# A change to a kernel

A Trainium2 kernel in raw Bass. Each change is traced through the code before it is run; then its result is given, and at the end why.

## The inputs

From the reference program:

~~~python
D_MODEL = 1024
BATCH = 1
SEQ = 256
DEPTH = 2
CHUNK = 64
Q_BLOCK = 128
ROPE_THETA = 500000.0
NORM_EPS = 1e-6
N_MIXERS = 2
DA_HEADS = 8
DA_HEAD_DIM = D_MODEL // (2 * DA_HEADS)
DA_ROT = DA_HEAD_DIM // 4
MLA_HEADS = 16
MLA_Q_RANK = 384
MLA_KV_RANK = 256
MLA_NOPE = 64
MLA_ROPE = 32
MLA_V = 64
FFN_HIDDEN = 2816
CONV_WIDTH = 3
N_DA_LAYERS = (DEPTH + N_MIXERS - 1) // N_MIXERS
N_MLA_LAYERS = DEPTH // N_MIXERS
N_CONV_LAYERS = (DEPTH + N_MIXERS - 1) // N_MIXERS
N_ATTN_LAYERS = DEPTH // N_MIXERS
N_HEADS = 16
N_KV_HEADS = 4
HEAD_DIM = D_MODEL // N_HEADS
GROUP = N_HEADS // N_KV_HEADS
WINDOW = 128
BLOCK = 128
NEG_INF = -1e30
N_BUCKETS = 32
MAX_DISTANCE = 128
PEER_HEADS = 8
N_KEYS = 128
N_EXPERTS = N_KEYS * N_KEYS
PEER_TOPK = 16
QUERY_DIM = 256
SUB_DIM = QUERY_DIM // 2
PEER_CHUNK = 128
RMS_EPS = 1e-6
_drawn_inputs = setup_inputs
def setup_inputs(seed=0):
    out = dict(first_inputs(seed))
    for name, value in second_inputs(seed + 1).items():
        if name != "x":
            out[name + "_2"] = value
    return out
def setup_inputs(seed=0):
    import zlib
    import numpy as np
    out = dict(_drawn_inputs(seed))
    spreads = {}
    factors = {'attn_norm_g': 2.85,
     'ffn_norm_g': 4.421,
     'da_subln_g': 4.836,
     'mla_q_norm_g': 8.0,
     'mla_kv_norm_g': 8.0,
     'ffn_conv_b': 4.578,
     'final_norm_g': 4.127,
     'attn_norm_g_2': 8.0,
     'attn_sink_2': 8.0,
     'rel_bias_2': 8.0,
     'ffn_norm_g_2': 8.0,
     'peer_w_q_2': 3.814,
     'peer_subkeys_2': 3.816,
     'peer_u_2': 4.225,
     'peer_v_2': 3.794,
     'final_norm_g_2': 2.879}
    for name, (base, spread) in spreads.items():
        noise = np.random.default_rng([zlib.crc32(name.encode()), seed]).standard_normal(out[name].shape)
        drawn = base * np.exp(spread * noise) if base else spread * noise
        out[name] = __import__('jax').numpy.asarray(drawn.astype(out[name].dtype))
    for name, factor in factors.items():
        out[name] = (out[name] * factor).astype(out[name].dtype)
    return out
~~~

## The kernel

This version passes the check below. Parts that the changes do not touch are left out, as marked.

~~~python
from contextlib import ExitStack
import numpy as np
import concourse.bass as bass
from concourse import mybir
ALU = mybir.AluOpType
ACT = mybir.ActivationFunctionType
AX = mybir.AxisListType
F32 = mybir.dt.float32
F32R = mybir.dt.float32r
U32 = mybir.dt.uint32
P = 128
T = 256
TT = T // P
D = 1024
KD = D // P
# ... lines 16 to 18 left out
DA_H, DA_DH, DA_ROT = 8, 64, 16
LAMBDA_INIT = 0.8 - 0.6 * float(np.exp(-0.3 * 0))
# ... lines 21 to 34 left out
def shape_constants():
# ... lines 36 to 50 left out
    large = exact + (np.log(nf / np.float32(exact)) / np.float32(np.log(MAX_DISTANCE / exact))
                     * np.float32(half - exact)).astype(np.int32)
# ... lines 53 to 64 left out
G_ATTN, G_FFN = 0, 2 * KD
# ... lines 66 to 84 left out
IN_X = TT * D // T
def program(nc, I, consts, hot, laid_columns, laid_rows, out):
# ... lines 87 to 134 left out
    with ExitStack() as ctx:
# ... lines 136 to 147 left out
        X = sb("X", [P, TT, D])
# ... lines 149 to 167 left out
        small = sb("small", [P, 256])
# ... lines 169 to 172 left out
        aside = nc.dram_tensor("x_aside", [P, TT, D], F32, kind="Internal").ap()
# ... lines 174 to 190 left out
        def lead_row(layer, j):
# ... lines 192 to 196 left out
            if j < KEPT:
                return X[:, (j - KEPT + IN_X) // 4, (j - KEPT + IN_X) % 4 * T:((j - KEPT + IN_X) % 4 + 1) * T]
            return gl[:, j % 2, :]
        sems = {}
        def S(name):
            if name not in sems:
                sems[name] = ctx.enter_context(nc.semaphore(name))
            return sems[name]
        raw_in = [S(f"raw_in{i}") for i in range(RING)]
        hi_made, lo_made, split_used = S("hi_made"), S("lo_made"), S("split_used")
        params_in = S("params_in")
        aux_full = S("aux_full")
        x_new = S("x_new")
        sq_made, ms_made, rt_made, xs_made, part_summed = S("sq_made"), S("ms_made"), S("rt_made"), S("xs_made"), S("part_summed")
        xt_hi, xt_lo = S("xt_hi"), S("xt_lo")
        XS = view(30720, TT, D)
        lamv = view(1024, 4, DA_DH)
        lamp = view(1024 + 256, 2, DA_DH)
# ... lines 215 to 217 left out
        fing = view(26000, D)
        lam_sum = small[:, 0:2]
        lamt = small[:, 240:248]
        neg_lam = small[:, 4:5]
        ss = small[:, 8:16]
        rstd = small[:, 16:24]
        sinks = small[:, 24:40]
        neg_sinks = small[:, 40:56]
        subg = small[:, 56:57]
        nmax = small[:, 64:96].rearrange("p (s t) -> p s t", t=TT)
        twice = small[:, 96:128].rearrange("p (s t) -> p s t", t=TT)
        den = small[:, 96:128]
        rden = small[:, 128:160].rearrange("p (s t) -> p s t", t=TT)
        sink_e = small[:, 160:192]
        sst = small[:, 192:208]
        rst = small[:, 208:224]
        rst_root = small[:, 64:80]
        sy, ms2, rt2, rs2, tmp2 = (small[:, 192:196], small[:, 196:198], small[:, 198:200], small[:, 200:202],
                                   small[:, 202:204])
        junk, junk2 = view(20480, TT, D), view(22528, TT, D)
        minus1 = small[:, 6:7]
        class Att:
            pass
        da = Att()
        da.name, da.nsub, da.nheads, da.e = "da", 2 * DA_H, DA_H, 2 * DA_DH
        da.scale = DA_DH ** -0.5
        da.nqt, da.nkt, da.rows = DA_H, DA_H, P
        qkv = view(0, TT, 3 * D)
        da.qsrc = lambda t, j: qkv[:, t, j * P:(j + 1) * P]
        da.ksrc = lambda t, j: qkv[:, t, D + j * P:D + (j + 1) * P]
        vda = view(24576, TT, DA_H, 2 * DA_DH + 1)
        da.v = lambda t, h: vda[:, t, h, :]
        da.qT, da.kT = view(6144, DA_H, T), [view(8192, DA_H, T), view(10240, DA_H, T)]
        da.S, da.PT = view(12288, 16, 384), view(18432, 4, 384)
        da.O = qkv[:, :, 0:D]
        da.place = lambda s: (s // 2, s // 2, s % 2)
        da.sq = view(19968, TT, D // 2)
        da.hb, da.otmp = view(21504, 5, 384), view(24064, TT, P)
        da.tmp = view(20992, 2, TT, 16, DA_ROT // 2)
        mla = Att()
        mla.name, mla.nsub, mla.nheads, mla.e = "mla", MLA_H, MLA_H, MLA_V
        mla.scale = MLA_DQK ** -0.5
# ... lines 260 to 268 left out
        mla.S, mla.PT = view(17728, 16, 384), view(23872, 8, 384)
        mla.O = view(4416, TT, D)
# ... lines 271 to 277 left out
        gqa.scale = GQA_DH ** -0.5
# ... lines 279 to 287 left out
        gqa.S, gqa.PT = view(7168, 16, 512), view(23552, 4, 512)
        gqa.O = gqkv[:, :, 0:D]
# ... lines 290 to 336 left out
        for name, kcs in (("n0", 8), ("oda", 8), ("n1", 8), ("n2", 8), ("mcq", 3), ("mck", 2), ("omla", 8), ("n3", 8),
# ... lines 338 to 341 left out
        for i, (name, adds, j) in enumerate((("n0", 0, 0), ("n1", 4, 0), ("n2", 8, 1), ("n3", 12, 1), ("f0", 16, 2), ("n4", 20, 2),
                                             ("n5", 24, 3), ("n6", 28, 4), ("n7", 32, 4), ("f1", 36, 5))):
            norms[name] = (i, adds, j)
        BEHIND = ("n0", "n2", "n6")
# ... lines 346 to 350 left out
        N_PARAMS = 7
# ... lines 352 to 357 left out
        def _(pe):
# ... lines 359 to 427 left out
            def wide(name, ah, al, kcs, within={}):
# ... lines 429 to 468 left out
                for h in range(2):
                    acc_free[G0 + h] = [(x_new, xadds[name] + 3 + h)]
# ... lines 471 to 482 left out
            def norm(name):
                base, kcs = xt[name]
                b = [aux((name, j), [(xt_lo, base + 2 * j + 2)]) for j in range(4)]
                adds = norms[name][1]
                src = X if name in BEHIND else XS
                for t in range(TT):
                    if name not in BEHIND:
                        pe.wait_ge(xs_made, 4 * norms[name][2] + 2 * t + 2)
                    elif adds:
                        pe.wait_ge(x_new, adds - 3 + 2 * t + 1)
                    else:
                        pe.wait_ge(S(f"x_in{t}"), 16)
                    for k in range(KD):
                        c = ((k % 2) * 2 + t) * P
                        i = pe.transpose(PS[:, b[k // 2], c:c + P], src[:, t, k * P:(k + 1) * P], ident)
                        if t and k % 2:
                            i.then_inc(aux_full, 1)
                fresh[0] = base
# ... lines 501 to 504 left out
            def attention(a, groups):
# ... lines 506 to 513 left out
                def pair(j):
# ... lines 515 to 517 left out
                    for t in range(TT):
# ... lines 519 to 522 left out
                        elif j < a.nkt:
# ... lines 524 to 562 left out
                def step(s, paired=False):
# ... lines 564 to 569 left out
                    if s == 7:
# ... lines 571 to 574 left out
                        if a is da:
                            pe.wait_ge(S("copied_act"), 6)
                            pe.wait_ge(S("copied_dve"), 6)
                    if s >= 7:
                        values(s - 7)
                    elif paired:
# ... lines 581 to 590 left out
            def peer(layer):
# ... lines 592 to 595 left out
                def hidden(i, ex=0, exa=0):
# ... lines 597 to 600 left out
                    elif layer:
# ... lines 602 to 643 left out
                for h in range(2):
                    acc_free[G0 + h] = [(x_new, xadds[f"peer{layer}"] + 3 + h)]
            def routing(layer):
# ... lines 647 to 691 left out
                n0 = len(aux_free)
                def batch(b, first=False):
                    bk = 4 + (n0 + b) % 4
# ... lines 695 to 711 left out
                aux_at[(wq, "dense")] = n0
            tcopy = (S("copied_act"), S("copied_dve"))
# ... lines 714 to 723 left out
            norm("n0")
# ... lines 725 to 727 left out
            pe.wait_ge(params_in, 16 * N_PARAMS)
# ... lines 729 to 749 left out
            def ffn(layer, nm):
                norm(nm)
# ... lines 752 to 770 left out
            norm("n2")
# ... lines 772 to 788 left out
            norm("n4")
# ... lines 790 to 796 left out
            for layer in range(2):
                if layer:
                    norm("n6")
# ... lines 800 to 814 left out
                norm("n7" if layer else "n5")
# ... lines 816 to 818 left out
        def _(act):
# ... lines 820 to 824 left out
                    act.wait_ge(split_used, B - RING + 1 + ex)
                cp.activation(hi[:, s, 0:size], raw[:, s, 0:size], ACT.Copy).then_inc(hi_made, 1)
            nxt = [0]
            def splits_to(B):
                while nxt[0] < B:
                    split(nxt[0], sizes.get(nxt[0], BLK))
                    nxt[0] += 1
            def turned(name, gain, first=0, ks=None):
                base, kcs = xt[name]
                for k in range(kcs) if ks is None else ks:
                    if k % 2 == 0:
                        act.wait_ge(aux_full, aux_at[(name, k // 2)])
                        b = aux_bank[(name, k // 2)]
                    sc = 1.0 if gain is None else (pT[:, gain + k:gain + k + 1] if isinstance(gain, int) else gain)
                    cp.activation(xh[:, first + k, :], PS[:, b, (k % 2) * T:(k % 2 + 1) * T], ACT.Copy,
                                  scale=sc).then_inc(xt_hi, 1)
            def norm(name, gain=None):
                i, adds, j = norms[name]
                def scale(t):
                    act.wait_ge(S("rstd_made"), 2 * i + t + 1)
                    cp.activation(XS[:, t, 512:D], X[:, t, 512:D], ACT.Copy, scale=rstd[:, t:t + 1]).then_inc(xs_made, 1)
                def root(t):
# ... lines 847 to 865 stand in the diff
                        root(0)
# ... lines 867 to 874 stand in the diff
                if whole:
# ... lines 876 to 881 stand in the diff
                    act.wait_ge(ms_made, 2 * i + 2 * t + 2)
                    cp.activation(rt2[:, t:t + 1], ms2[:, t:t + 1], ACT.Sqrt).then_inc(rt_made, 1)
                def scale(t):
                    act.wait_ge(S("rstd_made"), 2 * i + t + 1)
                    cp.activation(XS[:, t, 512:D], XS[:, t, 512:D], ACT.Copy, scale=rs2[:, t:t + 1]).then_inc(xs_made, 1)
                cp.activation(small[:, 58:59], ss[:, 4:5], ACT.Sqrt)
                for q, (t, w) in enumerate(quarters):
                    act.wait_ge(x_new, norms["f0"][1] - 3 + q)
                    cp.activation(junk[:, t, w], X[:, t, w], ACT.Square, scale=D ** -0.5,
                                  accum_out=ss[:, q:q + 1]).then_inc(sq_made, 1)
                    act.wait_ge(S("y_made"), q + 1)
                    cp.activation(junk2[:, t, w], XS[:, t, w], ACT.Square, scale=D ** -0.5,
                                  accum_out=sy[:, q:q + 1]).then_inc(sq_made, 1)
                    if q == 1:
                        root_both(0)
                scale(0)
                root_both(1)
                scale(1)
                turned("n4", gain)
                for t in range(TT):
                    cp.activation(ss[:, 6 + t:7 + t], ss[:, 4 + t:5 + t], ACT.Sqrt).then_inc(rt_made, 1)
            def rows_copy(name, g, G0, size, dst, bank_ex=0, ex=0):
                cp.copy(dst(0), PS[:, 2 * (G0 % 2), 0:size]).then_inc(S("copied_act"), 1)
            def attention(a):
                nm = a.name
                w_all = P * len(a.blocks)
                def soft(s):
# ... lines 909 to 911 left out
                    for t, c, w in a.segs:
                        cp.activation(a.hb[:, s % 5, c:c + w], a.S[:, s, c:c + w], ACT.Exp, scale=-2.0,
                                      bias=twice[:, s, t:t + 1]).then_inc(S(f"{nm}_guess_made"), 1)
                    act.wait_ge(S(f"{nm}_guess_made"), 2 * s + 2)
                    for t, c, w in a.segs:
                        cp.activation(a.S[:, s, c:c + w], a.S[:, s, c:c + w], ACT.Tanh, scale=-1.0,
                                      bias=nmax[:, s, t:t + 1]).then_inc(S(f"{nm}_tanh_made"), 1)
                def probs(s):
# ... lines 920 to 922 left out
                    cp.activation(a.PT[:, s % a.ring, 0:w_all], PS[:, aux_bank[(nm, "p", s)], 0:w_all], ACT.Square,
                                  scale=0.5, bias=minus1).then_inc(S(f"{nm}_pT_made"), 1)
# ... lines 925 to 928 left out
                def step(s, between=None):
                    for j in new_pairs(a, s) if s < a.nsub else ():
# ... lines 931 to 933 left out
                        cp.activation(a.qT[0:a.rows, j, :], PS[0:a.rows, aux_bank[(nm, "qk", j)], 0:T], ACT.Copy,
                                      scale=a.scale / 4).then_inc(S(f"{nm}_qT_made"), 1)
                    if between:
                        between()
                    if s == 0:
                        cp.activation(small[:, 58:59], ss[:, 4:5], ACT.Exp, scale=0.0)
# ... lines 940 to 943 left out
                    if a is da and s == a.nsub + 1:
                        cp.activation(small[:, 58:59], ss[:, 4:5], ACT.Sqrt)
                    if a is da and s in (a.nsub + 5, a.nsub + 7):
                        splits_to(plan["da_wo"][0] + (s - a.nsub - 3) // 2)
                    if a is da and s % 2 == 0 and 0 <= s - 10 < a.nsub:
                        h = (s - 10) // 2
                        act.wait_ge(S("da_o_read"), 2 * h + 2)
                        for t in range(TT):
                            cp.activation(da.sq[:, t, h % 4 * a.e:(h % 4 + 1) * a.e], da.O[:, t, h * a.e:(h + 1) * a.e], ACT.Square,
                                          accum_out=sst[:, t * DA_H + h:t * DA_H + h + 1]).then_inc(S("da_sq_made"), 1)
# ... lines 954 to 956 left out
                    if a is gqa and s == a.nsub + 2:
                        act.wait_ge(S("sink_recip"), 1)
                        cp.activation(sink_e, sink_e, ACT.Square, scale=2.0, bias=minus1).then_inc(S("sink_exp"), 1)
                def rest(first):
                    for s in range(first, a.nsub + (11 if a is da else 6)):
                        step(s)
                    if a is da:
                        act.wait_ge(S("da_ms_made"), 1)
                        cp.activation(rst_root, sst, ACT.Sqrt).then_inc(S("da_rt_made"), 1)
                        act.wait_ge(S("da_rst_made"), 1)
                        for h in (6, 7):
                            for t in range(TT):
                                o = da.O[:, t, h * a.e:(h + 1) * a.e]
                                cp.activation(o, o, ACT.Copy, scale=rst[:, t * DA_H + h:t * DA_H + h + 1]).then_inc(S("da_o_made_act"), 1)
                    else:
                        B = plan[f"{nm}_wo"][0]
                        splits_to(B + 1)
                        turned("o" + nm, None, 0, range(4))
                        splits_to(B + 2)
                        turned("o" + nm, None, 0, (4, 5))
                        splits_to(B + 4)
                        turned("o" + nm, None, 0, (6, 7))
                return step, rest, turn_v
            def after(B):
                act.wait_ge(split_used, B)
            def load(dst, src):
                act.dma_start(dst, src).then_inc(params_in, 16)
            load(con[:, P:], consts[:, P:])
            load(lamv, laid_rows[:, 0:4 * DA_DH].rearrange("o (k d) -> o k d", d=DA_DH).to_broadcast([P, 4, DA_DH]))
            load(sinks, laid_rows[:, 4 * DA_DH:].to_broadcast([P, GQA_H]))
            load(subg, I["da_subln_g"].rearrange("l (p o) -> p (l o)", o=1))
# ... lines 988 to 994 stand in the diff
                ex = it * 2
                act.wait_ge(split_used, B + 4 * g + 4 + ex * 4)
                src = PS[:, 2 * ((G0 + g) % 2), :]
                if g >= 4:
                    cp.activation(vda[:, 0, 4 * g - 16:4 * g - 12, 0:2 * DA_DH],
                                  src.rearrange("p (h e) -> p h e", e=2 * DA_DH), ACT.Copy,
                                  scale=rstd[:, 0:1]).then_inc(S("copied_act"), 1)
                else:
                    cp.activation(qkv[:, 0, bass.ds(g * D + it * 512, 512)], src, ACT.Copy,
                                  scale=rstd[:, 0:1]).then_inc(S("copied_act"), 1)
            with act.Fori(0, 2, 1) as it:
# ... lines 1006 to 1011 stand in the diff
            step, rest, _ = attention(da)
            for b in range(4):
                step(b, lambda: split(B + 20 + b))
            qkv_copy(4)
            for s in (4, 5, 6):
                step(s)
            qkv_copy(5)
            nxt[0] = B + 24
            rest(7)
            act.wait_ge(S("table_out"), 16)
            turned("oda", subg)
            splits_to(plan["da_wo"][0] + 8 + 2)
            def ffn(layer, nm, gain):
                norm(nm, gain)
                B, G0 = plan[f"up{layer}"]
                base = 11 * layer
                W = W_FFN + layer * 8 * FT
                def conv_a(g, it=0):
                    act.wait_ge(split_used, B + 4 * g + 4 + it * 8)
                    for n in range(4):
                        col = (2 * g + n if n < 2 else FT + 2 * g + n - 2) + it * 4
                        cp.activation(cbuf[:, g % 2, n, :], PS[:, 2 * ((G0 + g) % 2) + n // 2, (n % 2) * T:(n % 2 + 1) * T],
                                      ACT.Identity, scale=pT[:, bass.ds(W + 4 * FT + col, 1)],
                                      bias=pT[:, bass.ds(W + 6 * FT + col, 1)]).then_inc(S("conv_a"), 1)
                def silu(g, it=0):
                    act.wait_ge(S("conv_made"), 4 * (base + g) + 4 + it * 8)
                    cp.activation(sil[:, g % 2, :], cbuf[:, g % 2, 0:2, :].rearrange("p a b -> p (a b)"),
                                  ACT.Tanh, scale=0.5).then_inc(S("silu_made"), 1)
# ... lines 1040 to 1058 left out
                cp.activation(small[:, 58:59], ss[:, 2:3], ACT.Tanh)
# ... lines 1060 to 1067 left out
            norm("n2", G_ATTN + KD)
            def rows_linear(name, groups, dst, after=(), normed=None):
# ... lines 1070 to 1076 left out
                def copy(g):
# ... lines 1078 to 1082 left out
                    else:
                        act.wait_ge(S("rstd_made"), 2 * norms[normed][0] + 1)
                        cp.activation(o, ps, ACT.Copy, scale=rstd[:, 0:1]).then_inc(S("copied_act"), 1)
# ... lines 1086 to 1093 left out
            def squares(x, c0, c1):
                act.wait_ge(S("copied_dve"), copies + x + 1)
                act.wait_ge(S("copied_act"), copies + x + 1)
                for t in range(TT):
                    cp.activation(XS[:, t, c0:c1], proj[:, t, c0:c1], ACT.Square,
                                  accum_out=sst[:, 2 * x + t:2 * x + t + 1]).then_inc(S("mla_sq"), 1)
                act.wait_ge(S("mla_ms"), x + 1)
                cp.activation(sst[:, 4 + 2 * x:6 + 2 * x], sst[:, 2 * x:2 * x + 2], ACT.Sqrt).then_inc(S("mla_rt"), 1)
# ... lines 1102 to 1106 left out
            turned("mcq", G_MQ)
# ... lines 1108 to 1110 left out
            rows_linear("mla_uq", [([2, 1], 512, 0)] * 3,
                        lambda t, g: arena[:, 1344 + t * 1536 + g * 512:1344 + t * 1536 + (g + 1) * 512],
                        {0: lambda: turned("mck", G_MKV, MLA_QR // P)})
# ... lines 1114 to 1128 left out
            for g in range(6):
# ... lines 1130 to 1135 left out
                elif g < 4:
                    act.wait_ge(S("mix_u"), g - 1)
                    for k in range(4 * (g - 2), 4 * (g - 1)):
                        cp.activation(cvZ[:, k, :], cvU[:, k, :], ACT.Copy,
                                      scale=pT[:, W_CONV2 + KD + k:W_CONV2 + KD + k + 1]).then_inc(S("mix_z"), 1)
# ... lines 1141 to 1145 left out
            def routing(layer):
# ... lines 1147 to 1172 left out
                cp.activation(tv, tv, ACT.Tanh, scale=0.25).then_inc(S("weights_tanh"), 1)
# ... lines 1174 to 1176 left out
                cp.activation(tv, tv, ACT.Square, scale=2.0, bias=minus1).then_inc(S("weights_exp"), 1)
                for j in range(LEAD_FIRST - 2, LEAD_FIRST):
                    lead(j)
                n0 = aux_at[(wq, "dense")]
                def batch(b):
                    act.wait_ge(aux_full, n0 + b + 1)
                    src = PS[:, 4 + (n0 + b) % 4, :].rearrange("p (t i) -> p t i", t=4)
# ... lines 1184 to 1191 left out
            def peer(layer):
                B, _ = plan[f"peer{layer}"]
# ... lines 1194 to 1227 left out
            norm("n5", G_FFN2)
# ... lines 1229 to 1231 left out
            norm("n6", G_ATTN2)
# ... lines 1233 to 1235 left out
            def group_copy(g):
                act.wait_ge(split_used, B + 4 * g + 4)
                act.wait_ge(S("rstd_made"), 2 * norms["n6"][0] + 1)
                cp.activation(gqkv[:, 0, qkv_cols[g]:qkv_cols[g] + 512], PS[:, 2 * ((G0 + g) % 2), :], ACT.Copy,
                              scale=rstd[:, 0:1]).then_inc(S("copied_act"), 1)
# ... lines 1241 to 1251 left out
            norm("n7", G_FFN2 + KD)
# ... lines 1253 to 1255 left out
            norm("f1")
            for n, (t, w) in enumerate(((0, slice(0, D)),) + tuple(quarters[2:])):
                act.wait_ge(S("final_made"), n + 1)
                act.dma_start(out[0][t * P:(t + 1) * P, w], XS[:, t, w]).then_inc(S("out_done"), 16)
            act.wait_ge(S("out_done"), 48)
        @block.vector
        def _(dve):
# ... lines 1263 to 1265 left out
            def link(ins):
                chain[0] += 1
                ins.then_inc(step, 1)
                dve.wait_ge(step, chain[0])
# ... lines 1270 to 1274 left out
            def split(B, size=BLK, ex=0):
                s = B % RING
                dve.wait_ge(hi_made, made(B) + ex)
                V.tensor_tensor(lo[:, s, 0:size], raw[:, s, 0:size], hi[:, s, 0:size].bitcast(F32),
                                ALU.subtract).then_inc(lo_made, 1)
# ... lines 1280 to 1284 left out
            def exp_small(x, n, ni, r, p):
                link(V.tensor_scalar(x, x, -87.0, 88.0, ALU.max, ALU.min))
                link(V.tensor_scalar(n, x, 1.0 / float(np.log(2.0)), 12582912.0, ALU.mult, ALU.add))
                link(V.tensor_scalar(n, n, 12582912.0, None, ALU.subtract))
                link(V.scalar_tensor_tensor(r, n, -0.693359375, x, ALU.mult, ALU.add))
                link(V.scalar_tensor_tensor(r, n, 2.12194440054690583e-4, r, ALU.mult, ALU.add))
                terms = [1.0]
                for k in range(1, 9):
                    terms.append(terms[-1] / k)
                link(V.tensor_scalar(p, r, terms[8], None, ALU.mult))
                for k in range(7, 0, -1):
                    link(V.scalar_tensor_tensor(p, p, terms[k], r, ALU.add, ALU.mult))
                link(V.tensor_scalar(p, p, 1.0, None, ALU.add))
                link(V.tensor_scalar(n, n, 127.0, None, ALU.add))
                link(V.tensor_copy(ni, n))
                link(V.tensor_scalar(ni, ni, 23, None, ALU.logical_shift_left))
                link(V.tensor_tensor(x, p, ni.bitcast(F32), ALU.mult))
            nxt = [0]
            def splits_to(B):
                while nxt[0] < B:
                    split(nxt[0], sizes.get(nxt[0], BLK))
                    nxt[0] += 1
            def turned(name, gain, first=0, ks=None):
                base, kcs = xt[name]
                for k in range(kcs) if ks is None else ks:
                    b = aux_bank[(name, k // 2)]
                    dve.wait_ge(xt_hi, base + min(k - k % 2 + 2, kcs))
                    src = PS[:, b, (k % 2) * T:(k % 2 + 1) * T]
                    xhk = xh[:, first + k, :].bitcast(F32)
                    if gain is None:
                        i = V.tensor_tensor(xl[:, first + k, :], src, xhk, ALU.subtract)
                    else:
                        g = pT[:, gain + k:gain + k + 1] if isinstance(gain, int) else gain
                        i = V.scalar_tensor_tensor(xl[:, first + k, :], src, g, xhk, ALU.mult, ALU.subtract)
                    i.then_inc(xt_lo, 1)
            def mean(name, t):
                i, adds, j = norms[name]
                dve.wait_ge(sq_made, 4 * i + 2 * t + 2)
                V.tensor_scalar(ss[:, 4 + t:5 + t], ss[:, 2 * t:2 * t + 1], ss[:, 2 * t + 1:2 * t + 2], EPS, ALU.add,
                                ALU.add).then_inc(ms_made, 1)
            def root(name, t):
                i, adds, j = norms[name]
                dve.wait_ge(rt_made, 2 * i + t + 1)
                rsqrt(ss[:, 4 + t:5 + t], ss[:, 6 + t:7 + t], rstd[:, t:t + 1], rstd[:, 2 + t:3 + t]).then_inc(S("rstd_made"), 1)
            def scaled(name, t):
                i, adds, j = norms[name]
                dve.wait_ge(S("rstd_made"), 2 * i + t + 1)
                if name == "f1":
                    dve.wait_ge(S("gain_in"), 32)
                    for w in ((slice(0, 512), slice(512, D)) if t else (slice(0, D),)):
                        V.scalar_tensor_tensor(XS[:, t, w], X[:, t, w], rstd[:, t:t + 1], fing[:, w], ALU.mult,
                                               ALU.mult).then_inc(S("final_made"), 1)
                else:
                    V.tensor_scalar(XS[:, t, 0:512], X[:, t, 0:512], rstd[:, t:t + 1], None, ALU.mult).then_inc(xs_made, 1)
            def add_x(name, B_end, then, gain):
# ... lines 1340 to 1342 left out
                for q, (t, w) in enumerate(quarters):
                    if q < 3:
                        dve.wait_ge(part_summed, 3 * list(xadds).index(name) + q + 1)
                    else:
                        mean(then, 0)
# ... lines 1348 to 1350 left out
                    V.tensor_tensor(X[:, t, w], X[:, t, w], PS[:, 2 * ((G0 + q % 2) % 2) + t, :], ALU.add).then_inc(x_new, 1)
                if then in BEHIND:
                    turned(then, gain)
                    mean(then, 1)
# ... lines 1355 to 1361 left out
                mean(then, 1)
                root(then, 1)
                scaled(then, 1)
                if gain is not None:
                    turned(then, gain)
            def two_norms(gain):
                i, adds, _ = norms["f0"]
                _, G0 = plan["down1"]
                def add(q):
# ... lines 1371 to 1375 left out
                    V.tensor_tensor(X[:, t, w], X[:, t, w], PS[:, 2 * ((G0 + q % 2) % 2) + t, :], ALU.add).then_inc(x_new, 1)
                    dve.wait_ge(x_new, adds - 3 + q)
                    V.tensor_tensor(XS[:, t, w], X[:, t, w], fing[:, w], ALU.mult).then_inc(S("y_made"), 1)
                def means(t):
                    dve.wait_ge(sq_made, 4 * i + 4 * t + 3)
                    V.tensor_scalar(ss[:, 4 + t:5 + t], ss[:, 2 * t:2 * t + 1], ss[:, 2 * t + 1:2 * t + 2], EPS, ALU.add,
                                    ALU.add).then_inc(ms_made, 1)
                    dve.wait_ge(ms_made, 2 * i + 2 * t + 1)
                    link(V.tensor_scalar(tmp2[:, t:t + 1], ss[:, 4 + t:5 + t], EPS, sy[:, 2 * t:2 * t + 1], ALU.mult, ALU.add))
                    dve.wait_ge(sq_made, 4 * i + 4 * t + 4)
                    V.tensor_tensor(ms2[:, t:t + 1], tmp2[:, t:t + 1], sy[:, 2 * t + 1:2 * t + 2], ALU.add).then_inc(ms_made, 1)
                def root_both(t):
                    dve.wait_ge(rt_made, 2 * i + t + 1)
                    rsqrt(ms2[:, t:t + 1], rt2[:, t:t + 1], rs2[:, t:t + 1], tmp2[:, t:t + 1]).then_inc(S("rstd_made"), 1)
                def scale(t):
                    dve.wait_ge(S("rstd_made"), 2 * i + t + 1)
                    V.tensor_scalar(XS[:, t, 0:512], XS[:, t, 0:512], rs2[:, t:t + 1], None, ALU.mult).then_inc(xs_made, 1)
# ... lines 1393 to 1399 left out
                scale(0)
                means(1)
                root_both(1)
                scale(1)
                turned("n4", gain)
            def first_norm():
                i = norms["f0"][0]
                for t in range(TT):
                    dve.wait_ge(rt_made, 2 * i + 3 + t)
                    rsqrt(ss[:, 4 + t:5 + t], ss[:, 6 + t:7 + t], rstd[:, t:t + 1], rstd[:, 2 + t:3 + t]).then_inc(S("rstd_made"), 1)
                dve.wait_ge(S("rstd_made"), 2 * i + 4)
                for t in range(TT):
                    V.scalar_tensor_tensor(X[:, t, :], X[:, t, :], rstd[:, t:t + 1], fing, ALU.mult,
                                           ALU.mult).then_inc(x_new, 2)
                dve.wait_ge(x_new, norms["n4"][1])
            def wide(name, n, then, gain):
                splits_to(plan[name][0] + n + 2)
                if name == "down1":
                    two_norms(gain)
                    return
                add_x(name, plan[name][0] + n, then, gain)
            def rope(x1, x2, cos, sin, t1, t2, o1=None, o2=None):
# ... lines 1422 to 1424 left out
                last([V.tensor_tensor(o1, o1, t2, ALU.subtract), V.tensor_tensor(o2, o2, t1, ALU.add)])
            def clear_keys(a):
                v = vda if a is da else vback
                last([V.memset(a.kT[0][P // 2:P, :, :], 0.0), V.memset(a.kT[1][0:P // 2, :, :], 0.0),
                      V.memset(v[:, :, :, a.e:a.e + 1], 1.0)])
            def attention(a):
                nm = a.name
                cols = a.segs[-1][1] + a.segs[-1][2]
                def largest(s):
# ... lines 1434 to 1437 left out
                    for t, c, w in a.segs:
                        extra = gbias[:, 1 - t:3 - t, s, :] if a is gqa else mask[:, 2 * P - w:2 * P].unsqueeze(1)
                        k = w // P if a is gqa else 1
                        V.tensor_tensor_reduce(a.S[:, s, c:c + w].rearrange("p (k n) -> p k n", k=k),
                                               PS[:, b, c:c + w].rearrange("p (k n) -> p k n", k=k), extra, -1.0,
                                               neg_sinks[:, s:s + 1] if a is gqa else 3.0e38, ALU.add, ALU.min,
# ... lines 1444 to 1453 left out
                def head_out(h):
# ... lines 1455 to 1458 left out
                    link(V.tensor_scalar(rden[:, 2 * h + 1, :], rden[:, 2 * h + 1, :], neg_lam, None, ALU.mult))
# ... lines 1460 to 1486 left out
                def step(s, between=None):
# ... lines 1488 to 1504 left out
                    if a is gqa and s == a.nsub:
                        dve.wait_ge(S("gqa_max_made"), 2 * GQA_H)
                        V.tensor_tensor(sink_e.rearrange("p (s t) -> p s t", t=TT), nmax, sinks.unsqueeze(2).to_broadcast([P, GQA_H, TT]),
# ... lines 1508 to 1519 left out
                def close():
                    oview = a.O.rearrange("p t (h e) -> p t h e", e=a.e)
                    if a is da:
# ... lines 1523 to 1526 left out
                        rsqrt(sst, rst_root, rst, small[:, 240:256]).then_inc(S("da_rst_made"), 1)
                        dve.wait_ge(S("da_rst_made"), 1)
                        by_head = rst.rearrange("p (t h) -> p t h", t=TT)
                        for j in range(3):
                            hs = slice(2 * j, 2 * j + 2)
                            V.tensor_tensor(oview[:, :, hs], oview[:, :, hs],
                                            by_head[:, :, hs].unsqueeze(3).to_broadcast([P, TT, 2, a.e]),
                                            ALU.mult).then_inc(S("da_o_made2"), 1)
                        return
                    B = plan[f"{nm}_wo"][0]
                    for b in range(len(PARTS_AT[nm]), 4):
                        part_out(b)
                    splits_to(B + 1)
                    turned("o" + nm, None, 0, range(2))
                    part_out(4)
                    splits_to(B + 2)
                    turned("o" + nm, None, 0, range(2, 6))
                    splits_to(B + 4)
                    turned("o" + nm, None, 0, (6, 7))
                return step, rest
            link(V.memset(minus1, -1.0))
            V.memset(ss, 1.0).then_inc(S("set_up"), 1)
            dve.wait_ge(S("columns_in"), 16)
# ... lines 1550 to 1558 stand in the diff
            def qkv_copy(g, it=0):
                dve.wait_ge(split_used, B + 4 * g + 4 + it * 8)
                src = PS[:, 2 * ((G0 + g) % 2) + 1, :]
                if g >= 4:
                    V.tensor_scalar(vda[:, 1, 4 * g - 16:4 * g - 12, 0:2 * DA_DH],
                                    src.rearrange("p (h e) -> p h e", e=2 * DA_DH), rstd[:, 1:2], None,
                                    ALU.mult).then_inc(S("copied_dve"), 1)
                else:
# ... lines 1567 to 1581 stand in the diff
                dve.wait_ge(S("copied_act"), 2 * half + 2)
                dve.wait_ge(S("copied_dve"), 2 * half + 2)
                cos = con[:, C_DCOS + t * R:C_DCOS + (t + 1) * R].unsqueeze(1).unsqueeze(1).to_broadcast([P, 2, 8, R])
                sin = con[:, C_DSIN + t * R:C_DSIN + (t + 1) * R].unsqueeze(1).unsqueeze(1).to_broadcast([P, 2, 8, R])
# ... lines 1586 to 1592 stand in the diff
                if t:
                    V.tensor_copy(small[:, 5:6], neg_lam).then_inc(S("da_rows_ready"), 1)
            for g in range(4):
                for b in range(4):
# ... lines 1597 to 1602 stand in the diff
                if g == 1:
                    dve.wait_ge(aux_full, aux_at["rel"])
                    V.tensor_scalar(dsb[0:GQA_H, :], PS[0:GQA_H, 4 + (aux_at["rel"] - 1) % 4, :], 0.25, None,
                                    ALU.mult).then_inc(S("rel_table"), 1)
            for b in range(4):
                one(b, (lambda: rope_second(b)) if b < 2 else None)
                split(B + 20 + b)
            qkv_copy(4)
            for s in (4, 5, 6):
                one(s)
            qkv_copy(5)
            nxt[0] = B + 24
            rest(7)
            turned("oda", subg)
            wide("da_wo", 8, "n1", G_FFN)
            def ffn(layer):
                B, G0 = plan[f"up{layer}"]
                base = 11 * layer
                W = W_FFN + layer * 8 * FT
                def conv(g, back, it=0):
                    tap = 2 - back
                    done = S("conv_a") if back == 1 else S("conv_b")
# ... lines 1625 to 1642 left out
                def lo_out(g, it=0):
                    dve.wait_ge(S("act_hi"), base + g + 1 + it * 2)
                    V.tensor_tensor(actL[:, bass.ds(2 * g + it * 4, 2), :].rearrange("p a b -> p (a b)"), prod[:, g % 2, :],
                                    actH[:, bass.ds(2 * g + it * 4, 2), :].rearrange("p a b -> p (a b)").bitcast(F32),
                                    ALU.subtract).then_inc(S("act_lo"), 1)
# ... lines 1648 to 1674 left out
                wide(f"down{layer}", 22, *(("f0", G_CONV2) if layer else ("n2", G_ATTN + KD)))
            ffn(0)
            def rows_linear(name, groups, dst, after=(), normed=None):
# ... lines 1678 to 1685 left out
                for g in range(len(groups)):
# ... lines 1687 to 1690 left out
                    if normed is None:
                        V.tensor_copy(dst(1, g), ps).then_inc(S("copied_dve"), 1)
                    else:
                        dve.wait_ge(S("rstd_made"), 2 * norms[normed][0] + 2)
                        V.tensor_scalar(dst(1, g), ps, rstd[:, 1:2], None, ALU.mult).then_inc(S("copied_dve"), 1)
# ... lines 1696 to 1712 left out
            turned("mcq", G_MQ)
# ... lines 1714 to 1726 left out
            rows_linear("mla_uq", [([2, 1], 512, 0)] * 3,
                        lambda t, g: arena[:, 1344 + t * 1536 + g * 512:1344 + t * 1536 + (g + 1) * 512],
                        {0: lambda: turned("mck", G_MKV, MLA_QR // P)})
# ... lines 1730 to 1732 left out
            def rope_q(t):
                dve.wait_ge(S("copied_act"), tcopies["mla_uq"] + 3)
                dve.wait_ge(S("copied_dve"), tcopies["mla_uq"] + 3)
# ... lines 1736 to 1739 left out
            for g in range(4):
# ... lines 1741 to 1745 left out
                V.tensor_copy(mk[:, 1, 4 * g:4 * g + 4, 0:MLA_NOPE], both[:, :, 0, :]).then_inc(S("copied_dve"), 1)
# ... lines 1747 to 1749 left out
            dve.wait_ge(S("copied_dve"), tcopies["mla_ukv"] + 4)
            dve.wait_ge(S("mla_v0"), 4)
            dve.wait_ge(S("mla_v1"), 4)
            V.tensor_copy(small[:, 5:6], neg_lam).then_inc(S("mla_rows_ready"), 1)
# ... lines 1754 to 1758 left out
            for g in range(6):
                if g < 5:
                    splits_to(B + 4 * g + 8)
                if g == 0:
                    first_norm()
# ... lines 1764 to 1779 left out
                if g >= 4:
# ... lines 1781 to 1786 left out
                    V.tensor_tensor(actL[:, half, :], cvY[:, g - 4], actH[:, half, :].bitcast(F32), ALU.subtract).then_inc(S("mix_lo"), 1)
            wide("cout", 8, "n5", G_FFN2)
            def routing(layer):
# ... lines 1790 to 1830 left out
                V.tensor_tensor(cand2[:, :, :, 0:TOPK], tv, tv[:, :, :, 0:1].to_broadcast([P, TT, PH, TOPK]), ALU.subtract).then_inc(step, 1)
# ... lines 1832 to 1837 left out
                for r, step_p, first in ((ra, TOPK, 0), (rb, CUT, WHOLE * TOPK - WHOLE * CUT)):
                    link(V.tensor_scalar(r, tpf, 1.0 / step_p, -first / step_p - (step_p - 1) / (2.0 * step_p), ALU.mult, ALU.add))
                    link(V.tensor_scalar(r, r, whole, None, ALU.add))
                    link(V.tensor_scalar(r, r, whole, None, ALU.subtract))
# ... lines 1842 to 1845 left out
                V.tensor_tensor(rb, tpf, rows_end[:, 0], ALU.subtract).then_inc(S("places_made"), 1)
                dve.wait_ge(S("places_made"), layer + 1)
                for c in range(2):
# ... lines 1849 to 1855 left out
                    V.tensor_reduce(sel[:, c].rearrange("p t k -> p (t k)"), seltmp[c].rearrange("p g k m -> p (g k) m"),
                                    AX.X, ALU.add).then_inc(S("sel_made"), 1)
# ... lines 1858 to 1862 left out
                wsum = small[:, 224:240].rearrange("p (t h) -> p t h", t=TT)
                last([V.tensor_reduce(wsum, tv, AX.X, ALU.add)])
# ... lines 1865 to 1874 left out
                n0 = aux_at[(wq, "dense")]
                iota4 = iota.unsqueeze(1).to_broadcast([P, 4, P])
                hot = S("hot_made")
                def batch(b, ex=0):
                    if b >= HOTS:
                        dve.wait_ge(aux_full, n0 + b - HOTS + 1 + ex)
# ... lines 1881 to 1892 left out
            def peer(layer):
                B, _ = plan[f"peer{layer}"]
# ... lines 1895 to 1899 left out
                def x_low(n):
                    w = slice(2 * n, 2 * n + 2)
                    V.tensor_tensor(xl[:, w, :], xw[:, w, :], xh[:, w, :].bitcast(F32),
                                    ALU.subtract).then_inc(S("x_low"), 1)
# ... lines 1904 to 1916 left out
                def add_parts(i, ex=0):
                    dve.wait_ge(split_used, u_block(layer, i) + 1 + 2 * ex)
                    dve.wait_ge(S("a_made"), P * layer + i - 1 + ex)
                    V.tensor_reduce(gl[:, i % 2, :], PS[:, 6 + i % 2, :].rearrange("p (c t) -> p t c", c=2), AX.X,
# ... lines 1921 to 1938 left out
            clear_keys(gqa)
# ... lines 1940 to 1942 left out
            def group_copy(g):
                dve.wait_ge(split_used, B + 4 * g + 4)
                dve.wait_ge(S("rstd_made"), 2 * norms["n6"][0] + 2)
                V.tensor_scalar(gqkv[:, 1, qkv_cols[g]:qkv_cols[g] + 512], PS[:, 2 * ((G0 + g) % 2) + 1, :], rstd[:, 1:2], None,
                                ALU.mult).then_inc(S("copied_dve"), 1)
            def both_copied(g):
                dve.wait_ge(S("copied_act"), copies + g + 1)
                dve.wait_ge(S("copied_dve"), copies + g + 1)
# ... lines 1951 to 1954 left out
            last([V.tensor_copy(kdup[:, t], gqkv[:, t, D:D + GQA_KV * GQA_DH].rearrange("p (g d) -> p g d", d=GQA_DH)
                                .unsqueeze(2).to_broadcast([P, GQA_KV, 2, GQA_DH])) for t in range(TT)])
            V.tensor_copy(small[:, 5:6], neg_lam).then_inc(rows, 1)
# ... lines 1958 to 1960 left out
            V.tensor_copy(small[:, 5:6], neg_lam).then_inc(rows, 1)
# ... lines 1962 to 1965 left out
            V.tensor_copy(small[:, 5:6], neg_lam).then_inc(rows, 1)
# ... lines 1967 to 1971 left out
        def _(pool):
# ... lines 1973 to 1988 left out
            for layer in range(2):
# ... lines 1990 to 2007 left out
                def lead_low(i, ex=0):
# ... lines 2009 to 2012 left out
                    nc.gpsimd.tensor_tensor(Al[:, i % 2, :], g, Ah[:, i % 2, :].bitcast(F32), ALU.subtract).then_inc(S("a_made"), 1)
                def weigh(i, ex=0):
# ... lines 2015 to 2021 left out
                    nc.gpsimd.tensor_tensor(Al[:, s, :], Af[:, s, :], Ah[:, s, :].bitcast(F32), ALU.subtract).then_inc(S("a_made"), 1)
# ... lines 2023 to 2033 left out
        def _(sp):
            for t in range(TT):
                sp.dma_start(X[:, t, :], I["x"][0][t * P:(t + 1) * P, :]).then_inc(S(f"x_in{t}"), 16)
                if t == 0:
                    sp.dma_start(con[:, 0:P], consts[:, 0:P]).then_inc(S("ident_in"), 16)
            sp.dma_start(pT[:, :], laid_columns).then_inc(S("columns_in"), 16)
            def block_in(B, src, ex=0, shape=None):
# ... lines 2041 to 2052 left out
                elif len(src.shape) == 4:
# ... lines 2054 to 2104 left out
            sp.dma_start(fing, I["final_norm_g"].unsqueeze(0).to_broadcast([P, D])).then_inc(S("gain_in"), 16)
            even("cin", I["conv_w_in_2"][0], 6, (2, 3, 4, 5, 0, 1))
            wide("cout", I["conv_w_out_2"][0], KD)
            def peer(layer):
# ... lines 2109 to 2114 left out
                for i in range(LEAD):
                    u_in(i)
                    if i == 0:
                        sp.wait_ge(xs_made, 4 * norms["n7" if layer else "n5"][2] + 4)
                        sp.dma_start(aside, X[:, :, :]).then_inc(S("x_aside"), 16)
# ... lines 2120 to 2127 left out
                sp.dma_start(X[:, :, :], aside).then_inc(S("x_back"), 16)
# ... lines 2129 to 2144 left out
            sp.dma_start(fing, I["final_norm_g_2"].unsqueeze(0).to_broadcast([P, D])).then_inc(S("gain_in"), 16)
# ... lines 2146 to 2154 left out
def kernel(**inputs):
# ... lines 2156 to 2158 left out
    arrays, I = {}, {}
    for name in _INS:
# ... lines 2161 to 2163 left out
        if name == "peer_u_2":
            a = a.reshape(2, P, P, KD, P).transpose(0, 1, 4, 3, 2).reshape(2, P * P, D)
# ... lines 2166 to 2169 left out
        I[name] = nc.dram_tensor("in_" + name, a.shape, mybir.dt.from_np(a.dtype), kind="ExternalInput").ap()
# ... lines 2171 to 2182 left out
    out = nc.dram_tensor("out", (1, T, D), F32, kind="ExternalOutput").ap()
# ... lines 2184 to 2186 left out
~~~

## The check

Each version is built for the chip and then run in the instruction-level simulator with its race detector on. The run must end, and the outputs must be finite and agree with the reference within bounds. A version can fail by a data race, a semaphore race, a deadlock, NaN or inf, wrong values, a read of memory that it has not written, or a refusal by the build. The simulator fills memory that was never written with NaN and refuses most reads of bytes that still belong to an earlier tile.

## Change 1, to the kernel above

~~~diff
--- before.py
+++ after.py
@@ -847,19 +847,9 @@
                     act.wait_ge(ms_made, 2 * i + t + 1)
                     cp.activation(ss[:, 6 + t:7 + t], ss[:, 4 + t:5 + t], ACT.Sqrt).then_inc(rt_made, 1)
                 whole = name not in ("f0", "f1") + BEHIND
-                if not adds:
-                    act.wait_ge(S("set_up"), 1)
                 cp.activation(small[:, 58:59], ss[:, 4:5], ACT.Sqrt)
-                if not adds:
-                    act.wait_ge(S("columns_in"), 16)
-                    for b in range(4):
-                        splits_to(b + 1)
-                        turned(name, gain, 0, (2 * b, 2 * b + 1))
                 for q, (t, w) in enumerate(quarters):
-                    if adds:
-                        act.wait_ge(x_new, adds - 3 + q)
-                    elif q % 2 == 0:
-                        act.wait_ge(S(f"x_in{t}"), 16)
+                    act.wait_ge(x_new, adds - 3 + q)
                     cp.activation(XS[:, t, w], X[:, t, w], ACT.Square, scale=D ** -0.5,
                                   accum_out=ss[:, q:q + 1]).then_inc(sq_made, 1)
                     if q == (2 if name in ("n6", "f1") else 1):
@@ -867,8 +857,7 @@
                     if q == 2 and whole:
                         scale(0)
                 if name in BEHIND:
-                    if adds:
-                        turned(name, gain)
+                    turned(name, gain)
                     root(1)
                     return
                 root(1)
@@ -876,6 +865,21 @@
                     scale(1)
                 if gain is not None:
                     turned(name, gain)
+            def first_norm(gain):
+                act.wait_ge(S("set_up"), 1)
+                cp.activation(small[:, 58:59], ss[:, 4:5], ACT.Sqrt)
+                act.wait_ge(S("columns_in"), 16)
+                for q in range(4):
+                    splits_to(q + 1)
+                    turned("n0", gain, 0, (2 * q, 2 * q + 1))
+                    if q > 1:
+                        act.wait_ge(ms_made, q - 1)
+                        cp.activation(ss[:, 4 + q:5 + q], ss[:, 2 + q:3 + q], ACT.Sqrt).then_inc(rt_made, 1)
+                    if q < 2:
+                        act.wait_ge(S(f"x_in{q}"), 16)
+                        for h in range(2):
+                            cp.activation(XS[:, q, h * 512:(h + 1) * 512], X[:, q, h * 512:(h + 1) * 512], ACT.Square,
+                                          scale=D ** -0.5, accum_out=ss[:, 2 * q + h:2 * q + h + 1]).then_inc(sq_made, 1)
             def two_norms(gain):
                 i = norms["f0"][0]
                 def root_both(t):
@@ -988,7 +992,7 @@
             load(hotv[0:BUCKETS + 1, :], hot[:, 0:512])
             load(relv[0:BUCKETS, :], I["rel_bias_2"])
             load(relv[BUCKETS:BUCKETS + 1, :], hot[BUCKETS:BUCKETS + 1, 512:])
-            norm("n0", G_ATTN)
+            first_norm(G_ATTN)
             act.wait_ge(S("rstd_made"), 1)
             B, G0 = plan["da_qkv"]
             def qkv_copy(g, it=0):
@@ -1006,6 +1010,8 @@
                 for g in (0, 1):
                     for b in range(4):
                         split(B + 4 * (g + 1) + b, BLK, it * 8)
+                    if g:
+                        act.wait_ge(S("copied_dve"), 1)
                     qkv_copy(g, it)
             act.wait_ge(S("rel_table"), 1)
             act.dma_start(dtab, dsb[0:GQA_H, :]).then_inc(S("table_out"), 16)
@@ -1550,9 +1556,9 @@
             for b in range(4):
                 splits_to(b + 1)
                 turned("n0", G_ATTN, 0, (2 * b, 2 * b + 1))
-            mean("n0", 0)
+                if b in (1, 2):
+                    mean("n0", b - 1)
             root("n0", 0)
-            mean("n0", 1)
             root("n0", 1)
             dve.wait_ge(S("rstd_made"), 2)
             B, G0 = plan["da_qkv"]
@@ -1567,15 +1573,6 @@
                     c = g % 2 * D + g // 2 * 512
                     V.tensor_scalar(qkv[:, 1, c:c + 512], src, rstd[:, 1:2], None,
                                     ALU.mult).then_inc(S("copied_dve"), 1)
-            dve.wait_ge(params_in, 16 * N_PARAMS)
-            link(V.tensor_tensor(lamp, lamv[:, 0:2, :], lamv[:, 2:4, :], ALU.mult))
-            link(V.tensor_reduce(lam_sum, lamp, AX.X, ALU.add))
-            exp_small(lam_sum, lamt[:, 0:2], lamt[:, 2:4].bitcast(mybir.dt.int32), lamt[:, 4:6], lamt[:, 6:8])
-            link(V.tensor_scalar(sinks, sinks, 0.25, None, ALU.mult))
-            link(V.tensor_scalar(neg_sinks, sinks, -1.0, None, ALU.mult))
-            link(V.tensor_scalar(subg, subg, 1.0 - LAMBDA_INIT, None, ALU.mult))
-            link(V.tensor_tensor(neg_lam, lam_sum[:, 1:2], lam_sum[:, 0:1], ALU.subtract))
-            link(V.tensor_scalar(neg_lam, neg_lam, -LAMBDA_INIT, None, ALU.add))
             heads = qkv[:, :, 0:2 * D].rearrange("p t (x g d) -> p t x g d", x=2, d=DA_DH)
             R = DA_ROT // 2
             def rope_heads(half, t):
@@ -1586,7 +1583,16 @@
                 part = heads[:, t, :, 8 * half:8 * half + 8, :]
                 t1, t2 = (da.tmp[:, c, t].rearrange("p (x g) d -> p x g d", x=2) for c in range(2))
                 rope(part[:, :, :, 0:R], part[:, :, :, R:2 * R], cos, sin, t1, t2)
-            clear_keys(da)
+            def parameters():
+                dve.wait_ge(params_in, 16 * N_PARAMS)
+                link(V.tensor_tensor(lamp, lamv[:, 0:2, :], lamv[:, 2:4, :], ALU.mult))
+                link(V.tensor_reduce(lam_sum, lamp, AX.X, ALU.add))
+                exp_small(lam_sum, lamt[:, 0:2], lamt[:, 2:4].bitcast(mybir.dt.int32), lamt[:, 4:6], lamt[:, 6:8])
+                link(V.tensor_scalar(sinks, sinks, 0.25, None, ALU.mult))
+                link(V.tensor_scalar(neg_sinks, sinks, -1.0, None, ALU.mult))
+                link(V.tensor_scalar(subg, subg, 1.0 - LAMBDA_INIT, None, ALU.mult))
+                link(V.tensor_tensor(neg_lam, lam_sum[:, 1:2], lam_sum[:, 0:1], ALU.subtract))
+                link(V.tensor_scalar(neg_lam, neg_lam, -LAMBDA_INIT, None, ALU.add))
             one, rest = attention(da)
             def rope_second(t):
                 rope_heads(1, t)
@@ -1597,6 +1603,9 @@
                     split(B + 4 * (g + 1) + b)
                     if g == 2 and b % 2:
                         rope_heads(0, b // 2)
+                if g == 0:
+                    parameters()
+                    clear_keys(da)
                 if g == 2:
                     V.tensor_copy(small[:, 5:6], neg_lam).then_inc(S("da_rows_ready"), 1)
                 qkv_copy(g)
~~~

### Trace

1. Hunks in order.
   - Act `norm`: drops the `adds == 0` branches (`set_up`, `columns_in`, interleaved splits and `turned`, `x_in`). `x_new` waits become unconditional.
   - Act `norm`, BEHIND tail: `turned` becomes unconditional.
   - Act: new `first_norm`, touching `ss`, XS, X, `xh`, `sq_made`, `ms_made`, `rt_made`, `small[:, 58:59]`.
   - Act: the call `norm("n0", G_ATTN)` becomes `first_norm(G_ATTN)`.
   - Act Fori: `wait_ge(S("copied_dve"), 1)` before the copy of g=1.
   - DVE n0: the means move to b=1 and b=2.
   - DVE: the parameter block leaves its place before the projection (`lamv`, `lamp`, `sinks`, `subg`, `neg_lam`).
   - DVE: `clear_keys(da)` leaves its place and `parameters()` is defined.
   - DVE loop: both are called at g=0, after four splits and before `qkv_copy(0)`.

2. Does any other `norm` call still have adds 0? The table gives n1 4, n2 8, n3 12, f0 16 and so on; only n0 has 0. The Act stream no longer calls `norm("n0")`, so for n1 `adds - 3 + q` runs 1..4. For n2 and n6, `turned(name, gain)` was already taken. Closed.

3. Act `first_norm` with i=0.
   - q=0: split 0, turned k=0,1, `x_in0`, squares into `ss[0]`, `ss[1]`; `sq_made` becomes 2.
   - q=1: split 1, turned k=2,3, `x_in1`, squares into `ss[2]`, `ss[3]`; `sq_made` becomes 4.
   - q=2: split 2, turned k=4,5, `ms_made >= 1`, Sqrt of `ss[4]` into `ss[6]`; `rt_made` 1.
   - q=3: split 3, turned k=6,7, `ms_made >= 2`, Sqrt of `ss[5]` into `ss[7]`; `rt_made` 2.

   The slices `4+q` and `2+q` give exactly 6 from 4 and 7 from 5. The two column halves, each with scale D^-0.5, cover the 1024 columns, matching the sum in `mean`. Values agree with the old pairing.

4. DVE counterpart.
   - b=0: split, turned 0,1.
   - b=1: split, turned 2,3, then `mean("n0", 0)` waits `sq_made >= 2`.
   - b=2: split, turned 4,5, then `mean("n0", 1)` waits `sq_made >= 4`.
   - b=3: split, turned 6,7. Then root 0 waits `rt_made >= 1`, root 1 waits 2.

   Can these waits form a circle? `sq_made` 2 needs only Act q=0, which waits on PE transposes and on `x_in0`. DVE b=1 needs `xt_hi` 4 from Act q=1, which needs no mean. `sq_made` 4 comes in that same q=1. Act q=2 waits `ms_made` 1 only after its own turned 4,5, and DVE's mean 0 needs nothing of q=2. DVE b=2 needs `xt_hi` 6, put out before the Act `ms_made` wait. Act q=3 needs mean 1, which follows b=2 and needs `sq_made` 4, already there. DVE b=3 needs Act's q=3 `turned`, issued before the second `ms_made` wait. No cycle.

5. Is `ss` raced? DVE's `V.memset(ss, 1.0)` increments `set_up`, and Act waits it before the first touch. Mean 0 writes column 4 and reads 0, 1, while Act may be writing 2, 3: disjoint columns. The dummy Sqrt reads column 4; mean 0 overwrites it only after `sq_made` 2, whose increments come from later Act instructions. The Trainium skill states that ScalarE is strict FIFO, so the read is ahead. `rsqrt` reads columns 4 and 6 after `rt_made`, which follows `ms_made`, so the same-engine read of the mean also has a semaphore chain. Closed.

6. Are X and XS safe earlier? Each square follows `x_in{q}` for its own half. XS starts at 30720; the printed users there begin with later norms, and n0 is in BEHIND, so PE transposes X and not XS. The old code also squared into XS without waiting on `params_in`, so the earlier timing gains no new dependence on the parameter loads. `pT` is covered on Act by `columns_in`, and on DVE by its own wait before the loop.

7. The moved parameters. `lamv = view(1024, 4, 64)` occupies arena elements 1024..1279, and `lamp` 1280..1407. `qkv = view(0, TT, 3*D)`, so `qkv[:, 0, ...]` occupies 0..3071. Act writes `g * D + it * 512`:
   - it=0, g=0: 0..511.
   - it=0, g=1: 1024..1535.
   - it=1, g=0: 512..1023.
   - it=1, g=1: 1536..2047.

   So the write of it=0, g=1 covers both `lamv` and `lamp`. Could it run before DVE has read them? Formerly DVE's splits B+4.. came after the parameters, so `split_used` ordered this copy. Now splits B+4..B+7 come first and that order is gone. The replacement is `if g: act.wait_ge(S("copied_dve"), 1)`. The first `copied_dve` increment is DVE's `qkv_copy(0)`, issued after `parameters()`, and each instruction in that block is a `link`, which waits for its own `step` count. `lamp` is dead after its reduce, which is linked too. Closed. DVE's own copies start at element 3072 and miss both.

8. Does that new wait hang? `copied_dve` 1 needs DVE splits B+4..7, whose `hi` Act made in g=0 ahead of the wait; `params_in` 112 from seven loads (con, lamv, sinks, subg, hotv, relv, relv) issued before `first_norm`; and `split_used` B+4 from PE group 0, whose four blocks were split in `first_norm`. Act's splits B+8..11 precede the wait, as they preceded the copy before; they need ring slots freed by PE consuming earlier blocks, for which DVE's `lo` of B+4..7 no longer sits behind the parameters. None of these needs Act's g=1 copy. On trip it=1 the wait is already met. Only DVE increments `copied_dve`, so no mixed increments meet the count.

9. Do consumers of the parameters still follow them? `con[:, C_DCOS...]` is first read by `rope_heads` at g=2, after the g=0 `params_in` wait on the same engine. The first copy of `neg_lam` that raises `da_rows_ready` is at g=2. `subg` is read by `turned("oda", subg)` far later, after many DVE-to-Act semaphores. `sinks` serve gqa. The small columns (0:2, 4, 24:57, 240:248) miss `ss`/`rstd` at 8:24 and Act's column 58.

10. Does the Act copy of g=0 now meet a parameter DMA in flight? It writes 0..511 after `split_used` B+4; `lamv` is at 1024. The views of `hotv` and `relv` (lines 215 to 217) are left out, but the printed `pe.wait_ge(params_in, 16 * N_PARAMS)` sits on PE after its norm n0, and that is untouched. The exact PE placement of the rel product is left out and unchanged.

11. `clear_keys` later: it clears kT at 8192..12287 and the ones column of `vda`. The g=0 point precedes every `one(...)` step and the `da_rows_ready` increment at g=2. Act's later `vda` copy writes columns 0:128 only, leaving column 128. `da.tmp` at 20992 is outside it. No write of kT comes before the clear in DVE's order. Closed.

12. Weighing: no fault is found. The riskiest new access is Act's write of elements 1024..1535 over `lamv`/`lamp`, closed by `act.wait_ge(S("copied_dve"), 1)` behind the linked parameter block. The remaining doubt lies in the left-out hotv/relv views and PE order. The forecast is a pass.

Verdict before the run: it passes the check (chance of passing: 87 in 100).

### Result

The version passed the check.

## Why change 1 passed

A near version failed with a data race:

~~~text
RaceCondition: Single-core race (core 0)
WRITE(arena_49) without proper synchronization with prior op READ(arena_49) which is DVE instruction #29, but this WRITE is only synchronized with DVE instructions through #28.
Prior Instruction I-10814 : DVE TensorTensor wait:S[params_in]>=112 out=[dt.float32@arena_49_set+1280:[[32768, 128], [1, 128]]] in=[dt.float32@arena_49_set+1024:[[32768, 128], [1, 128]], dt.float32@arena_49_set+1152:[[32768, 128], [1, 128]]] op=AluOpType.mult  update:S[dve_step]++1
[cut]
~~~

From that version to this one:

~~~diff
--- before.py
+++ after.py
@@ -1011,4 +1011,6 @@
                     for b in range(4):
                         split(B + 4 * (g + 1) + b, BLK, it * 8)
+                    if g:
+                        act.wait_ge(S("copied_dve"), 1)
                     qkv_copy(g, it)
             act.wait_ge(S("rel_table"), 1)
~~~

The parameter block reads `lamv = view(1024, 4, DA_DH)`, arena elements 1024 to 1279, and writes `lamp`, 1280 to 1407. Act's `qkv_copy` at g=1, it=0 writes `bass.ds(g * D + it * 512, 512)`, 1024 to 1535, over both.

Before the change the block stood ahead of the DVE splits of B+4 to B+7. Act's `act.wait_ge(split_used, B + 4 * g + 4 + ex * 4)`, which for g=1 asks for B+8, therefore also placed this copy after the block. The change calls `parameters()` after those four splits, so that wait no longer covers it.

The new line `act.wait_ge(S("copied_dve"), 1)` restores the order. DVE's first `copied_dve` increment is in its `qkv_copy(0)`, which follows `parameters()`, and every instruction of the block is a `link`, waited for on DVE.

The near version differs only by that wait. Its message names the prior read, I-10814, the DVE multiply reading +1024 and +1152 and writing +1280, as DVE instruction #29, while the write is ordered only through #28. The writer's id is cut; likely it is Act's g=1, it=0 copy, with #28 the split of B+7. The deciding rule comes from the code and the message: a wait covers only what is ordered before the increment it counts.

The trace in hindsight. The forecast was right. Step 7 decided it: it set 1024 to 1535 against `lamv` and `lamp`, saw that `split_used` no longer ordered the copy, and found the `copied_dve` wait. Step 8 showed that this wait does not hang: seven loads of 16 give the 112 that the message also prints.

The pass settles, for this simulator, the doubts in steps 8 and 10 about ring slots and the `hotv`/`relv` views, which rested on left-out lines. Step 11's remark that no kT write precedes the clear also leaned on left-out attention lines. Timing on the chip is not run.

To carry over. When a block that reads scratch inside a reused buffer moves past the instructions whose semaphore ordered a later overwrite by another engine, list that overwrite's waits again and check that one of them counts an increment made after the block has completed.
